# A change to a kernel

A Trainium2 kernel in Tile. Each change is traced through the code before it is run; then its result is given, and at the end why.

## The inputs

From the reference program:

~~~python
D_MODEL = 1024
BATCH = 1
SEQ = 512
DEPTH = 2
CHUNK = 64
N_META = 16
Q_BLOCK = 128
DIFF_HEADS = 4
DIFF_HEAD_DIM = 64
DIFF_V_DIM = 2 * DIFF_HEAD_DIM
FOX_HEADS = 8
FOX_HEAD_DIM = 64
DIFF_QK_W = DIFF_HEADS * 2 * DIFF_HEAD_DIM
DIFF_V_W = DIFF_HEADS * DIFF_V_DIM
FOX_W = FOX_HEADS * FOX_HEAD_DIM
EVEN_IN_W = 2 * DIFF_QK_W + DIFF_V_W + 3 * FOX_W + FOX_HEADS
EVEN_MIX_W = DIFF_V_W + FOX_W
RET_HEADS = 4
RET_QK_DIM = D_MODEL // RET_HEADS
RET_V_DIM = 2 * RET_QK_DIM
RET_QK_W = RET_HEADS * RET_QK_DIM
RET_V_W = RET_HEADS * RET_V_DIM
RET_IN_W = 2 * RET_QK_W + 2 * RET_V_W
D_FF = 4 * D_MODEL
N_EVEN = (DEPTH + 1) // 2
N_ODD = DEPTH // 2
DEEPNORM_ALPHA = (2 * DEPTH) ** 0.25
DEEPNORM_BETA = (8 * DEPTH) ** -0.25
LN_EPS = 1e-5
RMS_EPS = 1e-6
kernel_name = "hybrid_diff_fox_retention_deepnorm"
F32 = jnp.float32
_drawn_inputs = setup_inputs
def setup_inputs(seed: int = 0) -> dict:
    key = jax.random.key(seed)
    ks = jax.random.split(key, 13)
    def nrm(k, shape, scale):
        return jax.random.normal(k, shape, F32) * scale
    beta = DEEPNORM_BETA
    x = nrm(ks[0], (BATCH, SEQ, D_MODEL), 1.0)
    meta_tokens = nrm(ks[1], (N_META, D_MODEL), 1.0)
    even_col_scale = jnp.concatenate([
        jnp.ones((2 * DIFF_QK_W,), F32), jnp.full((DIFF_V_W,), beta, F32),
        jnp.ones((2 * FOX_W,), F32), jnp.full((FOX_W,), beta, F32),
        jnp.ones((FOX_HEADS,), F32)])
    even_w_in = nrm(ks[2], (N_EVEN, D_MODEL, EVEN_IN_W), D_MODEL ** -0.5) * even_col_scale
    even_f_bias = jnp.linspace(1.0, 6.0, FOX_HEADS, dtype=F32) + nrm(ks[3], (N_EVEN, FOX_HEADS), 0.1)
    diff_lambda = nrm(ks[4], (N_EVEN, 4, DIFF_HEAD_DIM), 0.1)
    diff_subln_g = 1.0 + nrm(ks[5], (N_EVEN, DIFF_V_DIM), 0.02)
    even_w_out = nrm(ks[6], (N_EVEN, EVEN_MIX_W, D_MODEL), EVEN_MIX_W ** -0.5 * beta)
    ret_col_scale = jnp.concatenate([
        jnp.ones((2 * RET_QK_W,), F32), jnp.full((RET_V_W,), beta, F32), jnp.ones((RET_V_W,), F32)])
    ret_w_in = nrm(ks[7], (N_ODD, D_MODEL, RET_IN_W), D_MODEL ** -0.5) * ret_col_scale
    ret_w_out = nrm(ks[8], (N_ODD, RET_V_W, D_MODEL), RET_V_W ** -0.5 * beta)
    ln_g = 1.0 + nrm(ks[9], (DEPTH, 2, D_MODEL), 0.02)
    ln_b = nrm(ks[10], (DEPTH, 2, D_MODEL), 0.02)
    ffn_w1 = nrm(ks[11], (DEPTH, D_MODEL, D_FF), D_MODEL ** -0.5 * beta)
    ffn_w2 = nrm(ks[12], (DEPTH, D_FF, D_MODEL), D_FF ** -0.5 * beta)
    return {"x": x, "meta_tokens": meta_tokens, "even_w_in": even_w_in, "even_f_bias": even_f_bias,
            "diff_lambda": diff_lambda, "diff_subln_g": diff_subln_g, "even_w_out": even_w_out,
            "ret_w_in": ret_w_in, "ret_w_out": ret_w_out, "ln_g": ln_g, "ln_b": ln_b,
            "ffn_w1": ffn_w1, "ffn_w2": ffn_w2}
def setup_inputs(seed=0):
    import zlib
    import numpy as np
    out = dict(_drawn_inputs(seed))
    spreads = {}
    factors = {'diff_lambda': 24.458, 'diff_subln_g': 8.0, 'even_f_bias': 3.433}
    for name, (base, spread) in spreads.items():
        noise = np.random.default_rng([zlib.crc32(name.encode()), seed]).standard_normal(out[name].shape)
        drawn = base * np.exp(spread * noise) if base else spread * noise
        out[name] = __import__('jax').numpy.asarray(drawn.astype(out[name].dtype))
    for name, factor in factors.items():
        out[name] = (out[name] * factor).astype(out[name].dtype)
    return out
~~~

## The kernel

This version passes the check below.

~~~python
import math
from contextlib import ExitStack
import concourse.bass as bass
import concourse.tile as tile
from concourse import mybir
from concourse._compat import with_exitstack
F32 = mybir.dt.float32
F32R = mybir.dt.float32r
AF = mybir.ActivationFunctionType
ALU = mybir.AluOpType
AX = mybir.AxisListType
P = 128
D = 1024
KT = D // P
SEQ = 512
META = 16
L = SEQ + META
HALF = L // 2
STACK = 6 * META
CHUNK = 64
DIFF_HEADS = 4
FOX_HEADS = 8
RET_HEADS = 4
DFF = 4096
NG = 4
ALPHA = math.sqrt(2.0)
LAM_INIT = 0.8 - 0.6 * math.exp(0.0)
LN_EPS = 1e-5
RMS_EPS = 1e-6
BIG = 1.0e30
SQ_SCALE = 2.0 ** -40
N_STAG = 6
N_PRE = 3
LAST_SPLIT = 256
AHEAD = 4
MEAN_AT, VAR_AT = 0, 2
GROUP = 2
RET_GROUP = 2
RET_VAR = 0
ON_ACT = 1
DLAG = 1
FLAG = 1
GATE = mybir.DependencyInfo(mybir.DependencyClass.NoSync, mybir.DependencyReason.SCHED_ONLY)
def weight_plan():
    plan = []
    qa, ka, va, qb, kb, vb = (512 * i for i in range(6))
    def wide(name, c0):
        for kk in range(4):
            plan.append(("B", name, 0, 256 * kk, c0))
    def tall(name, c0, r0=0):
        plan.append(("A", name, 0, r0, c0))
    wide("even_w_in", va)
    for p in range(8):
        q0, k0 = (qa + P * p, ka + P * p) if p < 4 else (qb + P * (p - 4), kb + P * (p - 4))
        if p == 4:
            wide("even_w_in", vb)
        tall("even_w_in", q0)
        tall("even_w_in", k0)
    for f in range(KT):
        tall("even_w_out", P * f)
    def mlp(layer):
        def up(g, f):
            plan.append(("A", "ffn_w1", layer, 0, D * g + P * f))
        def down(g, f):
            plan.append(("A", "ffn_w2", layer, D * g, P * f))
        for f in range(8):
            up(0, f)
        for g in range(NG):
            if g + 1 < NG:
                up(g + 1, 0)
                up(g + 1, 1)
            for f in range(KT):
                down(g, f)
            if g + 1 < NG:
                for f in range(2, 8):
                    up(g + 1, f)
    mlp(0)
    def ret_qk(h):
        for base in (0, 1024):
            for t in range(2):
                tall("ret_w_in", base + 256 * h + P * t)
    ret_qk(0)
    for h in range(RET_HEADS):
        wide("ret_w_in", 2048 + 512 * h)
        for t in range(4):
            tall("ret_w_in", 4096 + 512 * h + P * t)
        if h + 1 < RET_HEADS:
            ret_qk(h + 1)
        if h % 2:
            for c in range(4):
                for g in (h - 1, h):
                    plan.append(("C", "ret_w_out", 0, 512 * g, 256 * c))
    mlp(1)
    return plan
@with_exitstack
def kernel_body(
    ctx: ExitStack,
    tc: tile.TileContext,
    x: bass.AP,
    w: bass.AP,
    wfb: bass.AP,
    fbias: bass.AP,
    lamv: bass.AP,
    subln: bass.AP,
    lnp: bass.AP,
    c_nb: bass.AP,
    c_fm: bass.AP,
    c_rd: bass.AP,
    c_rm: bass.AP,
    c_id: bass.AP,
    c_mb: bass.AP,
    c_sel: bass.AP,
    c_e4: bass.AP,
    out: bass.AP,
):
    nc = tc.nc
    act, dve, pe = nc.scalar, nc.vector, nc.tensor
    plan = weight_plan()
    cpool = ctx.enter_context(tc.tile_pool(name="cpool", bufs=1))
    upool = ctx.enter_context(tc.tile_pool(name="upool", bufs=44))
    rpool = ctx.enter_context(tc.tile_pool(name="rpool", bufs=3))
    spool = ctx.enter_context(tc.tile_pool(name="spool", bufs=64))
    ps_mm = ctx.enter_context(tc.tile_pool(name="ps_mm", bufs=2, space=bass.MemoryType.PSUM))
    ps_s = ctx.enter_context(tc.tile_pool(name="ps_s", bufs=4, space=bass.MemoryType.PSUM))
    def both(dt=F32, name="u"):
        return upool.tile([P, 2, L], dt, tag="u", name=name)
    def two(dt=F32, name="u"):
        t = both(dt, name)
        return t[:, 0, :], t[:, 1, :]
    def flat(dt, name):
        return both(dt, name).rearrange("p a b -> p (a b)")[:, :1024]
    def bank(name="bank"):
        return ps_s.tile([P, 512], F32, tag="s", name=name)
    def two_banks(name="mm"):
        return ps_mm.tile([P, 2, 512], F32, tag="mm", name=name)
    def small(shape, name="sm"):
        return spool.tile(shape, F32, tag="sm", name=name)
    def f(t):
        return t.bitcast(F32)
    def dup(t, n):
        return t.rearrange("p (o n) -> p o n", o=1).broadcast_to([P, 2, n])
    def use_log_exp(after=None):
        if after is None:
            act.preload_act_table_set("natural_log_exp_and_others")
        else:
            with tc.issue_after(after.ins):
                act.preload_act_table_set("natural_log_exp_and_others")
    queue = {"next": 0, "used": 0, "ready": [], "open": None}
    marks = {}
    def prepare():
        i = queue["next"]
        if i == len(plan):
            return
        queue["next"] += 1
        raw = rpool.tile([P, 1024], F32, tag="raw", name="raw")
        load = nc.sync.dma_start(out=raw, in_=w[i])
        if i - AHEAD in marks:
            tc.add_manual_dep(load.ins, marks[i - AHEAD], GATE, reason="weights on time")
        wh, wl = flat(F32R, "wh"), flat(F32R, "wl")
        act.copy(out=wh, in_=raw)
        dve.tensor_tensor(out=wl, in0=raw, in1=f(wh), op=ALU.subtract)
        queue["ready"].append((wh, wl))
    def weights(kind, ahead=2):
        while queue["next"] < min(len(plan), queue["used"] + 1 + ahead):
            prepare()
        assert plan[queue["used"]][0] == kind
        queue["open"] = queue["used"]
        queue["used"] += 1
        wh, wl = queue["ready"].pop(0)
        k, n = {"A": (8, P), "B": (2, 512), "C": (4, 256)}[kind]
        return tuple(t.rearrange("p (k n) -> p k n", k=k, n=n) for t in (wh, wl))
    PASSES = ((0, 0), (0, 1), (1, 0))
    def product(outs, pairs, lo=0, hi=None):
        hi = len(pairs) if hi is None else hi
        for k in range(lo, hi):
            lhs, rhs = pairs[k]
            for i, (a, b) in enumerate(PASSES):
                for dst, sel in outs:
                    mm = pe.matmul(dst, lhsT=lhs[a], rhs=sel(rhs[b]), start=k == 0 and i == 0,
                                   stop=k == len(pairs) - 1 and i == 2)
                    if queue["open"] is not None:
                        marks[queue["open"]] = mm.ins.name
                        queue["open"] = None
    def cols(c0, n):
        return lambda t: t[:, c0:c0 + n]
    def stationary(wt, k):
        return [wt[0][:, k, :], wt[1][:, k, :]]
    def dense_parts(wt, xs, span):
        c0, n = span
        pairs = [[stationary(wt, k), xs[k]] for k in range(len(xs))]
        if n == L:
            ps = two_banks()
            outs = [(ps[:, 0, :HALF], cols(0, HALF)), (ps[:, 1, :HALF], cols(HALF, HALF))]
            return ps[:, :, :HALF], outs, pairs
        ps = bank()
        return ps[:, :n], [(ps[:, :n], cols(c0, n))], pairs
    def dense(wt, xs, span):
        ps, outs, pairs = dense_parts(wt, xs, span)
        product(outs, pairs)
        return ps
    def dense_steps(wt, xs, span, size, done):
        ps, outs, pairs = dense_parts(wt, xs, span)
        for lo in range(0, len(pairs), size):
            product(outs, pairs, lo, lo + size)
            if lo + size < len(pairs):
                yield
        done(ps)
    def run_all(steps):
        for _ in steps:
            pass
    def on(t, span):
        c0, n = span
        v = t[:, c0:c0 + n]
        if n == L:
            v = v.rearrange("p (a b) -> p a b", a=2)
        return v
    ident = cpool.tile([P, P], F32, name="ident")
    ones = cpool.tile([P, P], F32, name="ones")
    lnp_sb = cpool.tile([P, 4, 2, KT], F32, name="lnp_sb")
    sub_sb = cpool.tile([P, 1], F32, name="sub_sb")
    lam = cpool.tile([P, 1], F32, name="lam")
    fb_sb = cpool.tile([FOX_HEADS, 1], F32, name="fb_sb")
    mb_sb = cpool.tile([META, 16, META], F32, name="mb_sb")
    sm_d = cpool.tile([META, 8, META], F32, name="sm_d")
    sm_f = cpool.tile([META, 8, META], F32, name="sm_f")
    e4_sb = cpool.tile([P, 4, 4], F32, name="e4_sb")
    wfb_sb = cpool.tile([P, KT, FOX_HEADS], F32, name="wfb_sb")
    wfb_h = cpool.tile([P, KT, FOX_HEADS], F32R, name="wfb_h")
    hm = cpool.tile([P, KT, STACK], F32R, name="hm")
    km = cpool.tile([P, 2, 2, STACK], F32R, name="km")
    wfb_l = cpool.tile([P, KT, FOX_HEADS], F32R, name="wfb_l")
    FULL = (0, L)
    use_log_exp()
    def split(src, dst=None, rows=slice(0, P), n=L):
        src = src[:, :n]
        h, l = dst or two(F32R, "s")
        act.copy(out=h[rows, :n], in_=src)
        dve.tensor_tensor(out=l[rows, :n], in0=src, in1=f(h)[rows, :n], op=ALU.subtract)
        return h, l
    def split_span(ps, span, scale=1.0, dst=None):
        h, l = dst or two(F32R, "s")
        act.activation(out=on(h, span), in_=ps, func=AF.Copy, scale=scale)
        if scale == 1.0:
            dve.tensor_tensor(out=on(l, span), in0=ps, in1=on(f(h), span), op=ALU.subtract)
        else:
            dve.scalar_tensor_tensor(out=on(l, span), in0=ps, scalar=scale, in1=on(f(h), span),
                                     op0=ALU.mult, op1=ALU.subtract)
        return h, l
    xs = []
    for j in range(KT // 2):
        raw = both(F32, "xf")
        for i in range(2):
            nc.sync.dma_start(out=raw[:, i, :], in_=x[2 * j + i])
        for i in range(2):
            xs.append(split(raw[:, i, :]))
        prepare()
    lv_sb, b4_sb = two(F32, "lv_b4")
    lv_sb = lv_sb[:, :256].rearrange("p (a b) -> p a b", a=4)
    b4_sb = b4_sb[:, :512].rearrange("p (a b) -> p a b", a=4)
    sel = two(F32, "sel") + two(F32, "sel")[:1]
    nb = two(F32, "nb") + two(F32, "nb")
    fm = two(F32, "fm")[0]
    dve.memset(ones, 1.0)
    def load_constants():
        for h in range(DIFF_HEADS):
            nc.sync.dma_start(out=nb[h], in_=c_nb[h])
        nc.sync.dma_start(out=mb_sb, in_=c_mb)
        nc.sync.dma_start(out=lv_sb, in_=lamv)
        nc.sync.dma_start(out=ident, in_=c_id)
        nc.sync.dma_start(out=wfb_sb, in_=wfb)
        nc.sync.dma_start(out=fb_sb, in_=fbias)
        for j in range(3):
            nc.sync.dma_start(out=sel[j][0:FOX_HEADS, :512], in_=c_sel[j])
        nc.sync.dma_start(out=fm, in_=c_fm)
        nc.sync.dma_start(out=e4_sb, in_=c_e4[:, :16].rearrange("p (a b) -> p a b", a=4))
        nc.sync.dma_start(out=b4_sb[0:4], in_=c_e4[0:4, 16:].rearrange("p (a b) -> p a b", a=4))
        nc.sync.dma_start(out=sub_sb, in_=subln)
        nc.sync.dma_start(out=lnp_sb, in_=lnp)
    def split_stack(src, low, n):
        t = two(F32R, "st")[0]
        act.copy(out=t[:STACK, :n], in_=src)
        rows = slice(32 * low, 32 * low + 32)
        dve.tensor_tensor(out=t[rows, :n], in0=src[rows, :], in1=f(t)[rows, :n], op=ALU.subtract)
        return t
    BLOCKS = [(META + P * t, P) for t in range(4)] + [(0, META)]
    def value_block(xs, wts, t, dst=None):
        c0, n = BLOCKS[t]
        ps = bank("v_ps")
        for k in range(KT):
            for i, (a, b) in enumerate(PASSES):
                pe.matmul(ps[:n, :], lhsT=xs[k][b][:, c0:c0 + n], rhs=wts[k // 2][a][:, k % 2, :],
                          start=k == 0 and i == 0, stop=k == KT - 1 and i == 2)
        return split(ps[:n, :], dst=dst, rows=slice(0, n), n=512)
    def meta_value_block(wts):
        ps = bank("v_ps")
        for k in range(KT):
            for a in range(2):
                pe.matmul(ps[:STACK, :], lhsT=hm[:, k, :], rhs=wts[k // 2][a][:, k % 2, :], start=k == 0 and a == 0,
                          stop=k == KT - 1 and a == 1)
        return split_stack(ps[:STACK, :], 2, 512)
    def value_streamed(xs):
        accs = [bank("v_ps") for _ in range(4)] + [two_banks("vm_ps")[:, 0, :]]
        for k in range(KT):
            if k % 2 == 0:
                wt = weights("B", ahead=3)
            for t, (c0, n) in enumerate(BLOCKS):
                for i, (a, b) in enumerate(PASSES):
                    pe.matmul(accs[t][:n, :], lhsT=xs[k][b][:, c0:c0 + n], rhs=wt[a][:, k % 2, :],
                              start=k == 0 and i == 0, stop=k == KT - 1 and i == 2)
        return [split(accs[t][:n, :], rows=slice(0, n), n=512) for t, (c0, n) in enumerate(BLOCKS)]
    va = value_streamed(xs)
    load_constants()
    def q_steps(size, into):
        return dense_steps(weights("A"), xs, FULL, size,
                           lambda ps: into.append(split_span(ps, FULL, scale=-0.125)))
    def k_steps(size, into):
        return dense_steps(weights("A"), xs, FULL, size, lambda ps: into.append(split_span(ps, FULL)))
    def lam_terms():
        prod = two(F32, "prod")[0][:, :64]
        dots = [small([P, 1], "dot") for _ in range(2)]
        for i in range(2):
            dve.tensor_tensor_reduce(out=prod, in0=lv_sb[:, 2 * i, :], in1=lv_sb[:, 2 * i + 1, :], scale=1.0,
                                     scalar=0.0, op0=ALU.mult, op1=ALU.add, accum_out=dots[i])
            act.activation(out=dots[i], in_=dots[i], func=AF.Exp)
        dve.scalar_tensor_tensor(out=lam, in0=dots[0], scalar=LAM_INIT, in1=dots[1], op0=ALU.add, op1=ALU.subtract)
    R8 = slice(0, FOX_HEADS)
    def forget_sums():
        act.copy(out=wfb_h, in_=wfb_sb)
        dve.tensor_tensor(out=wfb_l, in0=wfb_sb, in1=f(wfb_h), op=ALU.subtract)
        ps = two_banks("fb_ps")
        product([(ps[R8, 0, :HALF], cols(0, HALF)), (ps[R8, 1, :HALF], cols(HALF, HALF))],
                [((wfb_h[:, k, :], wfb_l[:, k, :]), xs[k]) for k in range(KT)])
        z, e, t, r = (v[R8] for v in two(F32, "fz") + two(F32, "ft"))
        dve.tensor_scalar(out=z.rearrange("p (a b) -> p a b", a=2), in0=ps[R8, :, :HALF], scalar1=fb_sb,
                          scalar2=None, op0=ALU.add)
        dve.scalar_tensor_tensor(out=e, in0=z, scalar=-1.0, in1=z, op0=ALU.mult, op1=ALU.max)
        act.activation(out=e, in_=e, func=AF.Exp, scale=-1.0)
        dve.tensor_scalar(out=t, in0=e, scalar1=1.0, scalar2=None, op0=ALU.add)
        dve.tensor_scalar(out=r, in0=t, scalar1=-1.0, scalar2=None, op0=ALU.add)
        dve.tensor_tensor(out=e, in0=e, in1=r, op=ALU.subtract)
        act.activation(out=t, in_=t, func=AF.Ln)
        act.activation(out=r, in_=t, func=AF.Exp, scale=-1.0)
        dve.tensor_tensor(out=e, in0=e, in1=r, op=ALU.mult)
        dve.tensor_tensor(out=t, in0=t, in1=e, op=ALU.add)
        dve.scalar_tensor_tensor(out=z, in0=z, scalar=0.0, in1=t, op0=ALU.min, op1=ALU.subtract)
        dve.memset(r, 1.0)
        cum = two(F32, "cum")[0][R8]
        dve.tensor_tensor_scan(out=cum, data0=r, data1=z, initial=0.0, op0=ALU.mult, op1=ALU.add)
        one = two(F32R, "one")[0]
        act.copy(out=one[R8], in_=r)
        return [t[R8] for t in split(cum, rows=R8)] + [one[R8]]
    def forget_rows(srcs):
        selr = two(F32R, "selr") + two(F32R, "selr")[:1]
        for j in range(3):
            act.copy(out=selr[j][R8, :512], in_=sel[j][R8, :512])
        table = []
        for g in range(2):
            sides = two(F32R, "rows")
            for side in range(2):
                ps = two_banks("rows_ps")
                m = 2 * g + side
                for b in range(2):
                    for j in range(3):
                        pe.matmul(ps[:, b, :HALF], lhsT=selr[j][R8, P * m:P * m + P],
                                  rhs=srcs[j][:, b * HALF:b * HALF + HALF], start=j == 0, stop=j == 2)
                act.copy(out=on(sides[side], FULL), in_=ps[:, :, :HALF])
            table.append(sides)
        return table
    def score_tile(q, k, rows, i, bias, fox, e):
        keys, c0 = META + P * (i + 1), META + P * i
        segs = [(0, keys)] if keys <= 512 else [(0, HALF), (HALF, HALF)]
        init = 3.0e38
        for k0, n in segs:
            ps = bank("s_ps")
            ops = [(q[a][rows, c0:c0 + P], k[b][rows, k0:k0 + n]) for a, b in PASSES]
            if fox is not None:
                (fq, fk), base = fox
                ops.append((fq[base:base + 32, c0:c0 + P], fk[base:base + 32, k0:k0 + n]))
            for j, (lhs, rhs) in enumerate(ops):
                pe.matmul(ps[:, :n], lhsT=lhs, rhs=rhs, start=j == 0, stop=j == len(ops) - 1)
            off = P * (3 - i) + k0
            low = small([P, 1], "low")
            dve.tensor_tensor_reduce(out=e[:, k0:k0 + n], in0=ps[:, :n], in1=bias[:, off:off + n], scale=1.0,
                                     scalar=init, op0=ALU.add, op1=ALU.min, accum_out=low)
            init = low
        s = small([P, 1], "sum")
        act.activation(out=e, in_=e, func=AF.Exp, bias=init, scale=-1.0, accum_out=s)
        return s
    def key_tiles(tiles):
        return [tiles[0][:, :META + P], tiles[0][:, META + P:2 * META + 3 * P], tiles[1][:, :META + 3 * P], tiles[2]]
    def meta_scores(q, k, rows, fox, slot, into):
        ps = bank("sm_ps")
        ops = [(q[a][rows, :META], k[b][rows, :META]) for a, b in PASSES]
        if fox is not None:
            (fq, fk), base = fox
            ops.append((fq[base:base + 32, :META], fk[base:base + 32, :META]))
        for j, (lhs, rhs) in enumerate(ops):
            pe.matmul(ps[:META, :META], lhsT=lhs, rhs=rhs, start=j == 0, stop=j == len(ops) - 1)
        dve.tensor_tensor(out=into[:, slot % 8, :], in0=ps[:META, :META], in1=mb_sb[:, slot, :], op=ALU.add)
    def turn(ps_list):
        banks = [[(0, i) for i in range(4)], [(1, 1), (1, 2), (1, 3), (3, 3)], [(2, 2), (2, 3)]]
        turned = []
        for blocks in banks:
            ps = bank("t_ps")
            for c, (j, i) in enumerate(blocks):
                pe.transpose(out=ps[:, P * c:P * c + P], in_=ps_list[i][:, META + P * j:META + P * j + P],
                             identity=ident)
            n = P * len(blocks)
            turned.append(split(ps[:, :n], n=n))
        ps = bank("t_ps")
        for i in range(4):
            pe.transpose(out=ps[:META, P * i:P * i + P], in_=ps_list[i][:, :META], identity=ident)
        turned.append(split(ps[:META, :512], rows=slice(0, META), n=512))
        return turned
    def mix_values(turned, v, vc0, ps):
        spans = [(0, 0, P, 0, 512, 0), (1, 1, P, 0, 384, 128), (2, 2, P, 0, 256, 256), (1, 3, P, 384, 128, 384),
                 (3, 4, META, 0, 512, 0)]
        stacked = not isinstance(v[4], tuple)
        if stacked:
            spans = spans[:4]
        for s, (src, blk, rows, s0, n, o0) in enumerate(spans):
            for i, (a, b) in enumerate(PASSES):
                pe.matmul(ps[:, o0:o0 + n], lhsT=v[blk][a][:rows, vc0:vc0 + P], rhs=turned[src][b][:rows, s0:s0 + n],
                          start=s == 0 and i == 0, stop=s == 4 and i == 2)
        if stacked:
            pe.matmul(ps, lhsT=v[4][:STACK, vc0:vc0 + P], rhs=turned[3][:STACK, :512], start=False, stop=True)
    os_ = [None] * KT
    od_t = [both(F32, "od") for _ in range(2)]
    od = [od_t[h // 2][:, h % 2, :] for h in range(4)]
    def diff_scores(h, q, k, filler):
        pools = [two(F32, "e") for _ in range(3)]
        maps = [key_tiles([t[m] for t in pools]) for m in range(2)]
        sums = {}
        def finish(i):
            e0, e1 = maps[0][i], maps[1][i]
            r0, r1 = small([P, 1], "r"), small([P, 1], "r")
            dve.reciprocal(out=r1, in_=sums[i, 1])
            if ON_ACT:
                dve.tensor_tensor(out=r1, in0=r1, in1=lam, op=ALU.mult)
                act.activation(out=e1, in_=e1, func=AF.Copy, scale=r1)
            else:
                dve.tensor_scalar(out=e1, in0=e1, scalar1=r1, scalar2=lam, op0=ALU.mult, op1=ALU.mult)
            dve.reciprocal(out=r0, in_=sums[i, 0])
            dve.scalar_tensor_tensor(out=e0, in0=e0, scalar=r0, in1=e1, op0=ALU.mult, op1=ALU.subtract)
        for i in range(4):
            for m in (1, 0):
                sums[i, m] = score_tile(q, k, slice(64 * m, 64 * m + 64), i, nb[h], None, maps[m][i])
                if m == DLAG and i:
                    finish(i - 1)
            next(filler, None)
        finish(3)
        for m in range(2):
            meta_scores(q, k, slice(64 * m, 64 * m + 64), None, 2 * h + m, sm_d)
        return maps[0]
    def diff_mix(h, turned):
        ps = bank("o_ps")
        mix_values(turned, va, P * h, ps)
        act.copy(out=od[h][:, META:], in_=ps)
    def meta_softmax(s, n):
        mn, sm, rs = (small([META, 8], nm)[:, :n] for nm in ("mmn", "msm", "mrs"))
        wide = lambda t: t.rearrange("p (a o) -> p a o", o=1).broadcast_to([META, n, META])
        dve.tensor_reduce(out=mn, in_=s, axis=AX.X, op=ALU.min)
        dve.tensor_tensor(out=s, in0=s, in1=wide(mn), op=ALU.subtract)
        act.activation(out=s, in_=s, func=AF.Exp, scale=-1.0)
        dve.tensor_reduce(out=sm, in_=s, axis=AX.X, op=ALU.add)
        dve.reciprocal(out=rs, in_=sm)
        dve.tensor_tensor(out=s, in0=s, in1=wide(rs), op=ALU.mult)
    def meta_turn(p, n):
        ps = bank("mt_ps")
        for i in range(n):
            pe.transpose(out=ps[:META, META * i:META * i + META], in_=p[:, i, :], identity=ident[:META, :META])
        return split(ps[:META, :META * n], rows=slice(0, META), n=META * n)
    def diff_meta_probs():
        meta_softmax(sm_d, 8)
        pairs = sm_d.rearrange("p (h m) k -> p h m k", m=2)
        dve.tensor_scalar(out=pairs[:, :, 1, :], in0=pairs[:, :, 1, :], scalar1=lam[:META], scalar2=None, op0=ALU.mult)
        pm = two(F32, "pm")[0][:META, :64].rearrange("p (a b) -> p a b", a=4)
        dve.tensor_tensor(out=pm, in0=pairs[:, :, 0, :], in1=pairs[:, :, 1, :], op=ALU.subtract)
        return pm
    def diff_meta_mix(pm):
        pt = meta_turn(pm, 4)
        ps = bank("mo_ps")
        for h in range(4):
            for i, (a, b) in enumerate(PASSES):
                pe.matmul(ps[:, META * h:META * h + META], lhsT=va[4][a][:META, P * h:P * h + P],
                          rhs=pt[b][:META, META * h:META * h + META], start=i == 0, stop=i == 2)
        for j in range(2):
            act.copy(out=od_t[j][:, :, :META],
                     in_=ps[:, 2 * META * j:2 * META * j + 2 * META].rearrange("p (a b) -> p a b", a=2))
    R4 = slice(0, 4)
    def diff_squares():
        sqs = [both(F32, "sq") for _ in range(2)]
        for sq, od in zip(sqs, od_t):
            dve.tensor_scalar(out=sq, in0=od, scalar1=2.0 ** 100, scalar2=-2.0 ** 100, op0=ALU.min, op1=ALU.max)
            act.activation(out=sq, in_=sq, func=AF.Square, scale=SQ_SCALE)
        return sqs
    def diff_power(sqs):
        ms = two_banks("ms_ps")
        for j, sq in enumerate(sqs):
            for i in range(2):
                h = 2 * j + i
                for b in range(2):
                    pe.matmul(ms[R4, b, :HALF], lhsT=e4_sb[:, h, :], rhs=sq[:, i, b * HALF:b * HALF + HALF],
                              start=h == 0, stop=h == 3)
        m, k, r, u = (v[R4] for v in two(F32, "m4") + two(F32, "r4"))
        dve.tensor_scalar(out=m.rearrange("p (a b) -> p a b", a=2), in0=ms[R4, :, :HALF], scalar1=2.0 ** 60,
                          scalar2=RMS_EPS * SQ_SCALE * SQ_SCALE, op0=ALU.min, op1=ALU.add)
        dve.tensor_scalar(out=k, in0=m, scalar1=2.0 ** 41, scalar2=None, op0=ALU.is_lt)
        use_log_exp(act.activation(out=u, in_=m, func=AF.Sqrt))
        dve.reciprocal(out=r, in_=u)
        newton(r, m, u)
        dve.tensor_tensor(out=r, in0=r, in1=k, op=ALU.mult)
        dve.tensor_scalar(out=sub_sb, in0=sub_sb, scalar1=(1.0 - LAM_INIT) * SQ_SCALE, scalar2=None, op0=ALU.mult)
        return r
    def diff_norm(r):
        for h in range(4):
            bc = two_banks("bc_ps")
            for b in range(2):
                pe.matmul(bc[:, b, :HALF], lhsT=b4_sb[R4, h, :], rhs=r[:, b * HALF:b * HALF + HALF],
                          start=True, stop=True)
            dve.scalar_tensor_tensor(out=on(od[h], FULL), in0=on(od[h], FULL), scalar=sub_sb, in1=bc[:, :, :HALF],
                                     op0=ALU.mult, op1=ALU.mult)
            os_[h] = split(od[h])
    def newton(r, v, u):
        dve.tensor_tensor(out=u, in0=r, in1=r, op=ALU.mult)
        dve.tensor_tensor(out=u, in0=u, in1=v, op=ALU.mult)
        dve.tensor_scalar(out=u, in0=u, scalar1=-0.5, scalar2=1.5, op0=ALU.mult, op1=ALU.add)
        dve.tensor_tensor(out=r, in0=r, in1=u, op=ALU.mult)
    def fox_scores(h, q, k, filler):
        rows = slice(64 * (h % 2), 64 * (h % 2) + 64)
        fox = (fox_rows[h // 4], 32 * (h % 4))
        es = key_tiles(two(F32, "e") + two(F32, "e")[:1])
        def finish(i, s):
            r = small([P, 1], "r")
            dve.reciprocal(out=r, in_=s)
            dve.tensor_scalar(out=es[i], in0=es[i], scalar1=r, scalar2=None, op0=ALU.mult)
        for i in range(4):
            s = score_tile(q, k, rows, i, fm, fox, es[i])
            if FLAG:
                if i:
                    finish(i - 1, last)
                last = s
            else:
                finish(i, s)
            next(filler, None)
        if FLAG:
            finish(3, last)
        meta_scores(q, k, rows, fox, 8 + h, sm_f)
        return es
    def fox_mix(h, turned):
        rows = slice(64 * (h % 2), 64 * (h % 2) + 64)
        if h % 2 == 0:
            os_[4 + h // 2] = two(F32R, "o")
        dh, dl = os_[4 + h // 2]
        ps = bank("o_ps")
        mix_values(turned, vb, P * (h // 2), ps)
        act.copy(out=dh[rows, META:], in_=ps[rows, :])
        dve.tensor_tensor(out=dl[rows, META:], in0=ps[rows, :], in1=f(dh)[rows, META:], op=ALU.subtract)
    def fox_meta(h0, h1):
        n = h1 - h0
        p = sm_f[:, h0:h1, :]
        meta_softmax(p, n)
        pt = meta_turn(p, n)
        ps = bank("mo_ps")
        for h in range(h0, h1):
            c = META * (h - h0)
            for i, (a, b) in enumerate(PASSES):
                pe.matmul(ps[:, c:c + META], lhsT=vb[4][a][:META, P * (h // 2):P * (h // 2) + P],
                          rhs=pt[b][:META, c:c + META], start=i == 0, stop=i == 2)
        for h in range(h0, h1):
            rows = slice(64 * (h % 2), 64 * (h % 2) + 64)
            dh, dl = os_[4 + h // 2]
            src = ps[rows, META * (h - h0):META * (h - h0) + META]
            act.copy(out=dh[rows, :META], in_=src)
            dve.tensor_tensor(out=dl[rows, :META], in0=src, in1=f(dh)[rows, :META], op=ALU.subtract)
    sums = forget_sums()
    got = []
    run_all(q_steps(8, got))
    run_all(k_steps(8, got))
    lam_terms()
    def chain(*steps):
        for part in steps:
            yield from part()
    def qk_filler(size, into):
        return chain(lambda: q_steps(size, into), lambda: (yield_once()), lambda: k_steps(size, into))
    def yield_once():
        yield
    def value_filler(bw, into):
        for t in range(4):
            into.append(value_block(xs, bw, t))
            yield
    waiting = None
    bw, vb = None, []
    for h in range(4):
        q, k = got
        got = []
        if h < 3:
            filler = qk_filler(4, got)
            if h == 0:
                next(filler)
        else:
            bw = [weights("B") for _ in range(4)]
            filler = value_filler(bw, vb)
        es = diff_scores(h, q, k, filler)
        run_all(filler)
        if waiting is not None:
            diff_mix(h - 1, waiting)
        if h == 1:
            fox_rows = forget_rows(sums)
        waiting = turn(es)
    pm = diff_meta_probs()
    vb.append(value_block(xs, bw, 4))
    bw = None
    diff_mix(3, waiting)
    waiting = None
    diff_meta_mix(pm)
    sqs = diff_squares()
    run_all(q_steps(8, got))
    r4 = diff_power(sqs)
    run_all(k_steps(8, got))
    sqs = None
    y_t = []
    early = []
    for h in range(8):
        if h % 2 == 0:
            q, k = got
            got = []
        if h < 6:
            filler = (q_steps if h % 2 == 0 else k_steps)(2, got)
        else:
            if h == 6:
                for j in range(KT // 2):
                    t = both(F32, "y")
                    for i in range(2):
                        nc.sync.dma_start(out=t[:, i, :], in_=x[2 * j + i])
                    y_t.append(t)
            parts = dense_parts(weights("A"), os_[:6] + [None] * 2, FULL)
            early.append(parts)
            def some(parts):
                for lo in (0, 2, 4):
                    product(parts[1], parts[2], lo, lo + 2)
                    yield
            filler = some(parts)
        es = fox_scores(h, q, k, filler)
        run_all(filler)
        if waiting is not None:
            fox_mix(h - 1, waiting)
        if h == 4:
            fox_meta(0, 4)
        if h == 0:
            diff_norm(r4)
        waiting = turn(es)
    q = k = got = nb = fm = fox_rows = xs = None
    fox_mix(7, waiting)
    waiting = None
    fox_meta(4, 8)
    va = vb = None
    y = [y_t[k // 2][:, k % 2, :] for k in range(KT)]
    def rsqrt_of(ps, n, scale, eps_col):
        (r, v), (u, _) = ((a[:, :n], b[:, :n]) for a, b in (two(F32, "rs"), two(F32, "ru")))
        dve.tensor_scalar(out=v, in0=ps[:, :n], scalar1=scale, scalar2=(LN_EPS, RMS_EPS)[eps_col],
                          op0=ALU.mult, op1=ALU.add)
        act.activation(out=r, in_=v, func=AF.Ln)
        act.activation(out=r, in_=r, func=AF.Exp, scale=-0.5)
        newton(r, v, u)
        return r
    def sum_rows(acc, n):
        ps = bank("sum_ps")
        pe.matmul(ps[:, :n], lhsT=ones, rhs=acc[:, :n], start=True, stop=True)
        return ps
    def tile_sum(tiles, n):
        acc = tiles[0]
        for t in tiles[1:]:
            dve.tensor_tensor(out=acc, in0=acc, in1=t, op=ALU.add)
        dve.tensor_tensor(out=acc[:, 0, :], in0=acc[:, 0, :], in1=acc[:, 1, :], op=ALU.add)
        return acc[:, 0, :]
    def layer_norm(span, li, hs, final=False):
        c0, n = span
        ys = [t[:, :, c0:c0 + n] for t in y_t]
        acc = both(F32, "acc")[:, :, :n]
        dve.tensor_tensor(out=acc, in0=ys[0], in1=ys[1], op=ALU.add)
        yield
        dve.tensor_tensor(out=acc, in0=acc, in1=ys[2], op=ALU.add)
        yield
        dve.tensor_tensor(out=acc, in0=acc, in1=ys[3], op=ALU.add)
        acc = tile_sum([acc], n)
        yield
        mu = dup(sum_rows(acc, n)[:, :n], n)
        sqs = []
        total = bank("sum_ps") if final else None
        for j, t in enumerate(ys):
            dve.scalar_tensor_tensor(out=t, in0=mu, scalar=-1.0 / D, in1=t, op0=ALU.mult, op1=ALU.add)
            sq = both(F32, "sq")[:, :, :n]
            act.activation(out=sq, in_=t, func=AF.Square)
            sqs.append(sq)
            if final:
                for i in range(2):
                    pe.matmul(total[:, :n], lhsT=ones, rhs=sq[:, i, :], start=j == 0 and i == 0, stop=j == 3 and i == 1)
        if not final:
            acc = tile_sum(sqs, n)
            yield
            total = sum_rows(acc, n)
        else:
            yield
        r = dup(rsqrt_of(total, n, 1.0 / D, 0), n)
        for j, t in enumerate(ys):
            dve.tensor_tensor(out=t, in0=t, in1=r, op=ALU.mult)
            for i in range(2):
                k = 2 * j + i
                g, b = lnp_sb[:, li, 0, k:k + 1], lnp_sb[:, li, 1, k:k + 1]
                if hs is not None:
                    act.activation(out=hs[j][0][:, i, c0:c0 + n], in_=t[:, i, :], func=AF.Identity, bias=b, scale=g)
                if final and i:
                    dve.tensor_scalar(out=t[:, i, :], in0=t[:, i, :], scalar1=g, scalar2=b, op0=ALU.mult, op1=ALU.add)
                else:
                    act.activation(out=t[:, i, :], in_=t[:, i, :], func=AF.Identity, bias=b, scale=g)
                if hs is None:
                    nc.sync.dma_start(out=out[k][:, c0 - META:c0 - META + n], in_=t[:, i, :])
            if hs is not None:
                hh, hl = (v[:, :, c0:c0 + n] for v in hs[j])
                dve.tensor_tensor(out=hl, in0=t, in1=f(hh), op=ALU.subtract)
                if li == 1 and c0 == 0:
                    for i, v in enumerate((hh, hl)):
                        dst = hm[:, 2 * j:2 * j + 2, :].rearrange("p k (c a n) -> p k c a n", c=3, a=2)
                        act.copy(out=dst[:, :, :, i, :], in_=f(v)[:, :, :META].rearrange(
                            "p k (o n) -> p k o n", o=1).broadcast_to([P, 2, 3, META]))
    def new_hidden():
        tiles = [(both(F32R, "hh"), both(F32R, "hl")) for _ in range(KT // 2)]
        return tiles, [(tiles[k // 2][0][:, k % 2, :], tiles[k // 2][1][:, k % 2, :]) for k in range(KT)]
    def step(norm, times=1):
        for _ in range(times):
            next(norm, None)
    def interleave(runs, norm):
        for i, run in enumerate(runs):
            run(i)
            if i in (0, 3):
                step(norm)
        step(norm)
    def tail(jobs, full, a, b, norm):
        skip = KT - len(jobs)
        n = KT - N_STAG
        for get, run in jobs[:n - skip]:
            run(get(), full)
        held = [(get(), run) for get, run in jobs[n - skip:]]
        first, second = norm(a), norm(b)
        for i, (wt, run) in enumerate(held):
            run(wt, a)
            if i < N_PRE:
                prepare()
            if i + n in (3, 5, 7):
                step(first)
        def later(i):
            held[i][1](held[i][0], b)
            if i + N_PRE < len(held):
                prepare()
            if i + n in (3, 5, 7):
                step(second)
        interleave([later] * len(held), first)
        return second
    def together(held, xs, span, norm=None):
        parts = [dense_parts(wt, xs, span) for wt, _ in held]
        for j in range(KT // 2):
            for _, outs, pairs in parts:
                product(outs, pairs, 2 * j, 2 * j + 2)
            if norm is not None and j == MEAN_AT:
                step(norm)
        for (_, put), (ps, _, _) in zip(held, parts):
            put(ps, span)
    def begin(jobs, xs, a, b, norm):
        held = [(get(), put) for get, put in jobs]
        together(held[:GROUP], xs, a, norm)
        for i in range(GROUP, len(held)):
            together(held[i:i + 1], xs, a)
            if i == VAR_AT:
                step(norm)
        step(norm)
        together(held[:GROUP], xs, b)
        for i in range(len(held)):
            if i >= GROUP:
                together(held[i:i + 1], xs, b)
            prepare()
    def add_into(y, scale):
        def put(ps, span):
            if scale is None:
                dve.tensor_tensor(out=on(y, span), in0=on(y, span), in1=ps, op=ALU.add)
            else:
                dve.scalar_tensor_tensor(out=on(y, span), in0=on(y, span), scalar=scale, in1=ps,
                                         op0=ALU.mult, op1=ALU.add)
        return put
    def job(xs, put, kind="A"):
        return (lambda: weights(kind), lambda wt, span: put(dense(wt, xs, span), span))
    H1, H2 = (0, HALF), (HALF, HALF)
    E1, E2 = (META, LAST_SPLIT), (META + LAST_SPLIT, SEQ - LAST_SPLIT)
    S_FULL, S1, S2 = (META, SEQ), (META, SEQ // 2), (META + SEQ // 2, SEQ // 2)
    def squared(dst):
        def put(ps, span):
            r, s = two(F32, "relu")
            n = span[1]
            a = r[:, :n].rearrange("p (a b) -> p a b", a=2) if n == L else r[:, :n]
            act.activation(out=a, in_=ps, func=AF.Relu)
            gh, gl = (t[:, span[0]:span[0] + n] for t in dst)
            act.activation(out=gh, in_=r[:, :n], func=AF.Square)
            dve.tensor_tensor(out=s[:, :n], in0=r[:, :n], in1=r[:, :n], op=ALU.mult)
            dve.tensor_tensor(out=gl, in0=s[:, :n], in1=f(gh), op=ALU.subtract)
        return put
    def mlp(hs, full, a, b, norm, gs):
        for g in range(NG):
            nxt = []
            def up(into, upto):
                while len(into) < upto:
                    dst = two(F32R, "g")
                    get, run = job(hs, squared(dst))
                    run(get(), full)
                    into.append(dst)
            up(gs, 8)
            if g + 1 < NG:
                up(nxt, 2)
            jobs = [job(gs, add_into(y[k], ALPHA if g == 0 else None)) for k in range(KT)]
            if g + 1 < NG:
                for get, run in jobs:
                    run(get(), full)
                up(nxt, 8)
            else:
                return tail(jobs, full, a, b, norm)
            gs = nxt
    def mlp_start(hs, a, b, norm):
        gs = [two(F32R, "g") for _ in range(N_STAG)]
        begin([(lambda: weights("A"), squared(d)) for d in gs], hs, a, b, norm)
        return gs
    ht, hs = new_hidden()
    for k, (ps, outs, pairs) in enumerate(early):
        for i in (6, 7):
            pairs[i][1] = os_[i]
        product(outs, pairs, 6, 8)
        add_into(y[k], ALPHA)(ps, FULL)
    early = ps = outs = pairs = None
    norm = tail([job(os_, add_into(y[k], ALPHA)) for k in range(2, KT)], FULL, H1, H2,
                lambda span, t=ht: layer_norm(span, 0, t))
    os_ = None
    gs = mlp_start(hs, H1, H2, norm)
    ht, h2 = new_hidden()
    norm = mlp(hs, FULL, H1, H2, lambda span, t=ht: layer_norm(span, 1, t), gs)
    gs = None
    hs = h2
    def ret_consts(h):
        d, m = two(F32, "rd")
        nc.sync.dma_start(out=d[:, :512], in_=c_rd[h])
        nc.sync.dma_start(out=m[:STACK, :512], in_=c_rm[h])
        return d, m
    def ret_qk():
        dst = [two(F32R, "qk") for _ in range(4)]
        for t in range(4):
            span = S_FULL if t < 2 else FULL
            split_span(dense(weights("A"), hs, span), span, dst=dst[t])
        return dst[:2], dst[2:]
    def ret_start(norm):
        dst = [two(F32R, "qk") for _ in range(4)]
        aw = [weights("A") for _ in range(4)]
        bw = [weights("B") for _ in range(4)]
        v = [None] * 5
        held = [(aw[t], lambda ps, span, t=t: split_span(ps, span, dst=dst[t])) for t in range(4)]
        q1 = (META, HALF - META)
        together(held[:2], hs, q1, norm)
        together(held[2:], hs, H1)
        if RET_VAR == 0:
            step(norm)
        v[0] = value_block(hs, bw, 0)
        if RET_VAR == 1:
            step(norm)
        v[4] = meta_value_block(bw)
        step(norm)
        together(held[:RET_GROUP], hs, H2)
        together(held[RET_GROUP:], hs, H2)
        return dst[:2], dst[2:], v, bw
    def ret_scores(q, k, d, m):
        banks = [[(META, P, 0, 512)], [(META + P, P, P, 384), (META + 3 * P, P, 3 * P, P)],
                 [(META + 2 * P, P, 2 * P, 256)], [(0, STACK, 0, 512)]]
        turned = []
        for t in range(2):
            for a in range(2):
                act.copy(out=km[:, t, a, :].rearrange("p (c n) -> p c n", n=META), in_=f(k[t][a])[:, :META].rearrange(
                    "p (o n) -> p o n", o=1).broadcast_to([P, STACK // META, META]))
        for bi, blocks in enumerate(banks):
            s = two(F32, "s")[0]
            used = 0
            for k0, rows, q0, n in blocks:
                ps = bank("s_ps")
                i = 0
                for t in range(2):
                    for a, b in PASSES:
                        pe.matmul(ps[:rows, :n], lhsT=k[t][a][:, k0:k0 + rows] if bi < 3 else km[:, t, a, :],
                                  rhs=q[t][b][:, META + q0:META + q0 + n], start=i == 0, stop=i == 5)
                        i += 1
                src = m if bi == 3 else d
                dve.tensor_tensor(out=s[:rows, used:used + n], in0=ps[:rows, :n], in1=src[:rows, :n], op=ALU.mult)
                used += n
            turned.append(split(s, n=used) if bi < 3 else split_stack(s[:STACK, :used], 1, used))
        return turned
    def ret_values(turned, v):
        os_, sqs = [], []
        for j in range(2):
            o, sq = both(F32, "o")[:, :, :512], both(F32, "sq")[:, :, :512]
            for i in range(2):
                ps = bank("o_ps")
                mix_values(turned, v, P * (2 * j + i), ps)
                act.copy(out=o[:, i, :], in_=ps)
            act.activation(out=sq, in_=o, func=AF.Square)
            os_.append(o)
            sqs.append(sq)
        return os_, sqs
    def ret_gate(os_, sqs):
        acc = tile_sum(sqs, 512)
        gates = [both(F32, "gate")[:, :, :512] for _ in range(2)]
        for e in range(4):
            ps = dense(weights("A"), hs, S_FULL)
            silu = act.activation(out=gates[e // 2][:, e % 2, :], in_=ps, func=AF.Silu)
            if e == 0:
                use_log_exp(silu)
                r = dup(rsqrt_of(sum_rows(acc, 512), 512, 1.0 / 512, 1), 512)
                for o in os_:
                    dve.tensor_tensor(out=o, in0=o, in1=r, op=ALU.mult)
        use_log_exp(silu)
        ys = []
        for g, o in zip(gates, os_):
            dve.tensor_tensor(out=g, in0=g, in1=o, op=ALU.mult)
            yh, yl = both(F32R, "yh")[:, :, :512], both(F32R, "yl")[:, :, :512]
            act.copy(out=yh, in_=g)
            dve.tensor_tensor(out=yl, in0=g, in1=f(yh), op=ALU.subtract)
            ys += [(yh[:, i, :], yl[:, i, :]) for i in range(2)]
        return ys
    def out_jobs(ys, scale):
        held = []
        def out_job(c):
            t, j = c // 2, c % 2
            def get():
                if len(held) == t:
                    held.append([weights("C") for _ in range(2)])
                return held[t]
            def run(wts, span):
                c0, n = span
                ps = bank()
                pairs = [(stationary([p[:, :, P * j:P * j + P] for p in wts[i // 4]], i % 4), ys[i]) for i in range(8)]
                product([(ps[:, :n], cols(c0 - META, n))], pairs)
                add_into(y[c], scale)(ps[:, :n], span)
            return get, run
        return [out_job(c) for c in range(KT)]
    consts = ret_consts(0)
    q, k, v, bw = ret_start(norm)
    ys = []
    for h in range(RET_HEADS):
        if h:
            bw = [weights("B") for _ in range(4)]
            v = [None] * 5
        for t in range(5):
            if t == (0 if h == 2 else 2 if h == 0 else 1):
                turned = ret_scores(q, k, *consts)
            if v[t] is None:
                v[t] = value_block(hs, bw, t) if t < 4 else meta_value_block(bw)
        bw = None
        outs = ret_values(turned, v)
        turned = v = None
        ys += ret_gate(*outs)
        outs = None
        if h + 1 < RET_HEADS:
            consts = ret_consts(h + 1)
            q, k = ret_qk()
        if h % 2:
            jobs = out_jobs(ys, ALPHA if h == 1 else None)
            ys = []
            if h == 1:
                for get, run in jobs:
                    run(get(), S_FULL)
            else:
                ht, h2 = new_hidden()
                norm = tail(jobs, S_FULL, S1, S2, lambda span, t=ht: layer_norm(span, 2, t))
    jobs = None
    hs = h2
    ys = None
    gs = mlp_start(hs, S1, S2, norm)
    norm = mlp(hs, S_FULL, E1, E2, lambda span: layer_norm(span, 3, None, span is E2), gs)
    step(norm, 3)
def kernel(**inputs):
    import numpy as np
    import concourse.bacc as bacc
    from concourse.bass_utils import run_bass_kernel_spmd
    given = {k: np.asarray(v) for k, v in inputs.items()}
    f32 = np.float32
    x = np.concatenate([given["meta_tokens"], given["x"][0]], axis=0)
    tiles = []
    for kind, name, layer, r0, c0 in weight_plan():
        kt, n = {"A": (8, 128), "B": (2, 512), "C": (4, 256)}[kind]
        block = given[name][layer][r0:r0 + 128 * kt, c0:c0 + n]
        tiles.append(block.reshape(kt, 128, n).transpose(1, 0, 2).reshape(128, 1024))
    p = np.arange(P)[:, None]
    col = np.arange(L)[None, :]
    q_pos = META + 384 + p
    dist = np.abs(q_pos - col).astype(np.float64)
    hidden = (col + CHUNK - META) // CHUNK > (q_pos + CHUNK - META) // CHUNK
    slopes = 2.0 ** (-8.0 * np.arange(1, DIFF_HEADS + 1) / DIFF_HEADS)
    c_nb = np.stack([np.where(hidden, BIG, s * dist) for s in slopes])
    c_fm = np.where(col > q_pos, BIG, 0.0)
    log_gamma = np.log1p(-(2.0 ** (-5.0 - np.arange(RET_HEADS))))
    i = np.arange(512)[None, :]
    c_rd = np.stack([np.where(p // CHUNK > i // CHUNK, 0.0, np.exp(lg * np.abs(i - p)) / 16.0) for lg in log_gamma])
    m = np.arange(META)[:, None]
    c_rm = np.stack([np.tile(np.exp(lg * (i + META - m)) / 16.0, (STACK // META, 1)) for lg in log_gamma])
    mi, mj = np.arange(META)[:, None], np.arange(META)[None, :]
    c_mb = np.zeros((META, 16, META))
    for h in range(DIFF_HEADS):
        c_mb[:, 2 * h] = c_mb[:, 2 * h + 1] = slopes[h] * np.abs(mi - mj)
    c_mb[:, 8:] = np.where(mj > mi, BIG, 0.0)[:, None, :]
    c_sel = np.zeros((3, FOX_HEADS, 4, P))
    for h in range(FOX_HEADS):
        g, base = h // 4, 32 * (h % 4)
        c_sel[0, h, 2 * g, base] = -1.0
        c_sel[1, h, 2 * g, base + 1] = -1.0
        c_sel[2, 0, 2 * g, base + 2:base + 4] = 1.0
        c_sel[2, 0, 2 * g + 1, base:base + 2] = 1.0
        c_sel[0, h, 2 * g + 1, base + 2] = 1.0
        c_sel[1, h, 2 * g + 1, base + 3] = 1.0
    c_e4 = np.zeros((P, 16 + 4 * P))
    for h in range(4):
        c_e4[:, 5 * h] = 1.0 / P
        c_e4[h, 16 + P * h:16 + P * h + P] = 1.0
    layout = {
        "x": np.ascontiguousarray(x.T).reshape(KT, P, L),
        "w": np.stack(tiles),
        "wfb": given["even_w_in"][0][:, 3072:].reshape(KT, P, FOX_HEADS).transpose(1, 0, 2),
        "fbias": given["even_f_bias"][0].reshape(FOX_HEADS, 1),
        "lamv": np.broadcast_to(given["diff_lambda"][0], (P, 4, 64)),
        "subln": given["diff_subln_g"][0].reshape(P, 1),
        "lnp": np.stack([given["ln_g"].reshape(4, KT, P), given["ln_b"].reshape(4, KT, P)], axis=1).transpose(3, 0, 1, 2),
        "c_nb": c_nb.astype(f32),
        "c_fm": c_fm.astype(f32),
        "c_rd": c_rd.astype(f32),
        "c_rm": c_rm.astype(f32),
        "c_id": np.eye(P, dtype=f32),
        "c_mb": c_mb.astype(f32),
        "c_sel": c_sel.reshape(3, FOX_HEADS, 512).astype(f32),
        "c_e4": c_e4.astype(f32),
    }
    nc = bacc.Bacc("TRN2", target_bir_lowering=False, num_devices=1)
    arrays, args = {}, []
    for name, a in layout.items():
        a = np.ascontiguousarray(a)
        arrays[f"in_{name}"] = a
        args.append(nc.dram_tensor(f"in_{name}", a.shape, mybir.dt.from_np(a.dtype), kind="ExternalInput").ap())
    args.append(nc.dram_tensor("out", (KT, P, SEQ), F32, kind="ExternalOutput").ap())
    with tile.TileContext(nc, schedule_with_timeline_sim=True) as tc:
        kernel_body(tc, *args)
    r = run_bass_kernel_spmd(nc, [arrays], core_ids=[0])
    got = r.results[0]["out"].reshape(D, SEQ)
    return np.ascontiguousarray(got.T).reshape(1, SEQ, D)
~~~

## The check

Each version is built for the chip and then run in the instruction-level simulator with its race detector on. The run must end, and the outputs must be finite and agree with the reference within bounds. A version can fail by a data race, a semaphore race, a deadlock, NaN or inf, wrong values, a read of memory that it has not written, or a refusal by the build. The simulator fills memory that was never written with NaN and refuses most reads of bytes that still belong to an earlier tile. Tile gives a tile its slot at its first write; tiles of one tag take their slots in the order in which the code first writes them, while other ready work may be reordered; a deadlock over slots is found when the kernel is built. The race detector takes semaphore waits and drains, with what follows from them, as order. Queue order serves between TensorE's matmuls and transposes, except in the row-tile case below; on another engine it does not order a compute instruction's write after an earlier compute instruction's read, whatever the distance. It also counts as data races, when nothing orders them, two engines on one PSUM bank and 32-partition quadrant, reads included; two matmuls from different row tiles of one tiling mode into one bank and quadrant; and two Pool instructions in which different Q7 cores both read or both write the same 16 partitions, the cores being counted from each operand's start partition. A wait on an engine's compute instruction covers its earlier compute instructions. Most reads of SBUF or PSUM bytes last written under another tensor's name are refused, padding included.

## Change 1, to the kernel above

~~~diff
--- before.py
+++ after.py
@@ -37,6 +37,7 @@
 GROUP = 2
 RET_GROUP = 2
 RET_VAR = 0
+WIDE = 6
 ON_ACT = 1
 DLAG = 1
 FLAG = 1
@@ -397,16 +398,25 @@
         for j, (lhs, rhs) in enumerate(ops):
             pe.matmul(ps[:META, :META], lhsT=lhs, rhs=rhs, start=j == 0, stop=j == len(ops) - 1)
         dve.tensor_tensor(out=into[:, slot % 8, :], in0=ps[:META, :META], in1=mb_sb[:, slot, :], op=ALU.add)
-    def turn(ps_list):
+    def turn(ps_list, wide=True):
         banks = [[(0, i) for i in range(4)], [(1, 1), (1, 2), (1, 3), (3, 3)], [(2, 2), (2, 3)]]
-        turned = []
-        for blocks in banks:
-            ps = bank("t_ps")
+        def flip(ps, blocks):
             for c, (j, i) in enumerate(blocks):
                 pe.transpose(out=ps[:, P * c:P * c + P], in_=ps_list[i][:, META + P * j:META + P * j + P],
                              identity=ident)
-            n = P * len(blocks)
-            turned.append(split(ps[:, :n], n=n))
+        turned = []
+        if wide:
+            ps = two_banks("t_ps")
+            h, l = (both(F32R, "turned")[:, :, :512] for _ in range(2))
+            for b in range(2):
+                flip(ps[:, b, :], banks[b])
+            act.copy(out=h, in_=ps)
+            dve.tensor_tensor(out=l, in0=ps, in1=f(h), op=ALU.subtract)
+            turned = [(h[:, b, :], l[:, b, :]) for b in range(2)]
+        for blocks in banks[len(turned):]:
+            ps = bank("t_ps")
+            flip(ps, blocks)
+            turned.append(split(ps, n=P * len(blocks)))
         ps = bank("t_ps")
         for i in range(4):
             pe.transpose(out=ps[:META, P * i:P * i + P], in_=ps_list[i][:, :META], identity=ident)
@@ -607,7 +617,7 @@
             diff_mix(h - 1, waiting)
         if h == 1:
             fox_rows = forget_rows(sums)
-        waiting = turn(es)
+        waiting = turn(es, h < WIDE)
     pm = diff_meta_probs()
     vb.append(value_block(xs, bw, 4))
     bw = None
~~~

### Trace

1. The diff, hunk by hunk.
- Hunk 1 adds `WIDE = 6`.
- Hunk 2 gives `turn` the argument `wide=True` and moves the transposes into `flip`. When wide, block lists 0 and 1 go into one `two_banks("t_ps")` tile (pool `ps_mm`, tag "mm", 2 slots of 2 banks). The high and low parts go into two `both` tiles (tag "u", 44 slots). Block list 2 still uses `bank` (tag "s", 4 slots), now as `split(ps, n=...)`.
- Hunk 3 passes `h < WIDE` in the diff loop. The call `turn(es)` in the fox loop is untouched.

2. Which calls are wide? In the diff loop h runs 0 to 3, so `h < 6` is true every time. The fox loop still reads `waiting = turn(es)`, which takes the default `wide=True`. All 12 calls are therefore wide, fox heads 6 and 7 included, and `WIDE` limits nothing.

3. Does every read cover written bytes only? `banks[0]` and `banks[1]` have 4 blocks each, so `flip(ps[:, b, :], ...)` writes columns 0 to 511 of both banks on 128 partitions. `act.copy(out=h, in_=ps)` reads [128, 2, 512], all written. `h` and `l` are `[:, :, :512]` of [128, 2, 528] tiles, so the shapes match. `mix_values` reads `turned[0]` at 0:512, `turned[1]` at 0:384 and 384:512, and `turned[2]` at 0:256. For list 2, `split` begins with `src = src[:, :n]` and n = 256, which is exactly the two transposed blocks. `banks[len(turned):]` is evaluated once, as `banks[2:]`, so the order in `turned` stays 0, 1, 2, meta.

4. Are the operands legal? Each transpose writes 128 fp32 columns at offset 0, 128, 256 or 384 inside one bank. The subtraction has one PSUM input, `in0=ps`, and one SBUF input, `f(h)`. The Trainium skill page "PSUM — Partial Sum Buffer" limits a VectorE instruction to one tensor input from PSUM, and that limit is met. The Trainium skill page "Advanced Engine Details and Errata" states that trn2 can read several PSUM banks in one instruction. The subtraction reads `h`, which the ScalarE copy writes, so the two engines' reads of `ps` are ordered by that dependency.

5. Does tag "u" grow? Before the change, three `split` calls and the meta `split` took 4 tiles per turn. After it, `h`, `l`, the list 2 `split` and the meta `split` also take 4. All four are read by the same `mix_values` as before, so the live count of tag "u" does not rise.

6. Tag "mm" in the diff loop has 2 slots. At h = 0 the filler's `q_steps` and `k_steps` each take one `two_banks` tile through `dense_parts` with n == L. Each ends with `done(ps)`, which is `split_span`. `run_all(filler)` finishes both before `turn`, so their readers precede the "t_ps" tile and do not depend on it. At h = 1, `forget_rows` takes four "rows_ps" tiles, each read by its own `act.copy` at once. At h = 3 the value filler uses only `bank`. In every trip "t_ps" finds a slot whose release needs nothing later, and its own release needs only the copy and the subtraction.

7. Tag "mm" in the fox loop, h = 0 to 5. The filler takes one tile and releases it at `split_span`. At h = 0, `diff_norm` takes four "bc_ps" tiles, each consumed by the next `scalar_tensor_tensor`. At each `turn` both slots are free or about to be, so these six trips go through.

8. Fox h = 6. The line `parts = dense_parts(weights("A"), os_[:6] + [None] * 2, FULL)` makes an "mm" tile, called E0 here, and appends it to `early`. `some(parts)` writes it with `product(parts[1], parts[2], lo, lo + 2)` for lo = 0, 2, 4. E0 has no reader until after the loop, at `product(outs, pairs, 6, 8)` and `add_into(y[k], ALPHA)(ps, FULL)`. It therefore holds one slot. The wide `turn` at h = 6 writes its tile, T6, into the other slot, and T6 is released after its copy and subtraction. The count is 2 of 2, which still works.

9. Fox h = 7. A second `dense_parts` makes E1, first written by the filler inside `fox_scores`. It takes the slot T6 freed, and it is also held until after the loop. Then `waiting = turn(es)` asks for `two_banks("t_ps")`, called T7. Tiles of one tag are first written in code order, so the order is E0, T6, E1, T7, and T7 cannot slip ahead of E1. At the first write of T7, both slots belong to E0 and E1.

10. Can E0 or E1 be released without T7? Each release needs its `add_into`, which reads `ps` after `product(outs, pairs, 6, 8)`. That product uses `pairs[i][1] = os_[i]` for i in (6, 7). The tile `os_[7]` is `os_[4 + h // 2]` for h = 6 and 7. Its rows 64 to 127 are written by `fox_mix(7, waiting)`, through `act.copy(out=dh[rows, META:], in_=ps[rows, :])`. That `ps` comes from `mix_values(turned, vb, ...)`, which reads `turned[0]` and `turned[1]`, the `h` and `l` copied out of T7. The chain is closed: T7 needs a slot, the slot needs `add_into` on E0 or E1, that needs all of `os_[7]`, and `os_[7]` needs T7. It is a data dependency, so no reordering of ready work breaks it.

11. Why the earlier version had no such cycle: its `turn` used only `bank("t_ps")` from tag "s", so the two held "mm" tiles were never asked to give way. Enlarging by chance is excluded too, since `ps_mm` has `bufs=2` and the two pools together fill 2 × 2 + 4 = 8 banks.

12. Remaining places. The retention part builds `turned` in `ret_scores` and does not call `turn`, so it is unaffected. Tag "s" now takes 2 tiles per turn instead of 4, which eases that pool. No semaphore is written by hand and no wait is removed.

13. Weighing. Coverage, shapes, operands and the "u" count close in steps 3 to 5, and tag "mm" is sufficient up to fox h = 6. At fox h = 7 a third live "mm" tile is required while two slots are held by tiles whose release depends on it. This holds on every schedule, and a slot deadlock is found when the kernel is built, before any value is computed. The forecast is a deadlock over the "mm" slots.

Verdict before the run: it deadlocks (chance of passing: 2 in 100).

### Result

The version deadlocked.

~~~text
DeadlockException: Deadlock detected!
Tile raw_3367 (needed by I-3368, InstDMACopy from kernel.py::157) is waiting for a slot of tag 'raw' (without tag= or offset=, a tile's tag is its name) of pool 'rpool' (bufs=3); all of that tag's slots are held by raw_3349, raw_3355, raw_3361.
Tile t_ps_3232 (needed by I-3235, InstMatmult from kernel.py::405) is waiting for a slot of tag 'mm' of pool 'ps_mm' (bufs=2); all of that tag's slots are held by mm_2962, mm_3113.
If the tiles on a line above must be live at the same time, raise bufs= for their tag or give some of them another tag.
  line 1059, in kernel: with tile.TileContext(nc, schedule_with_timeline_sim=True) as tc:
~~~

## Trying a fix

Steps 9 and 10 found it, and step 2 names the untouched call `turn(es)`: `t_ps_3232` is T7, and `mm_2962` and `mm_3113` are E0 and E1, holding both slots of `bufs=2`. The `raw` line is likely a stall behind the same cycle.

~~~diff
--- before.py
+++ after.py
@@ -660,5 +660,5 @@
         if h == 0:
             diff_norm(r4)
-        waiting = turn(es)
+        waiting = turn(es, h < WIDE)
     q = k = got = nb = fm = fox_rows = xs = None
     fox_mix(7, waiting)
~~~

Fox heads 6 and 7 now turn through three `bank` tiles as before the change, so E0 and E1 can keep both "mm" slots until `add_into`. Diff heads 0 to 3 and fox heads 0 to 5 stay wide, with at most two live "mm" tiles. Tag "u" still takes 4 tiles per turn. What remains is a second fault hidden behind the deadlock, such as a two-bank access or tag "u" order; the shapes and coverage recounted make that unlikely. Chance of passing: 92 in 100.

The patched version passed the check.

The run confirms that narrow turns at fox heads 6 and 7 clear the deadlock and that no second fault was behind it; the patched version was not run on a chip. The patch cures the fault for the check. It gives up the wide turn at two of 12 calls. The forecast's "three `bank` tiles as before the change" is short by one: the meta block takes a fourth. In the diff loop `h < WIDE` is still always true.

## Why change 1 failed

The rule is the message's own: a tile waits while all slots of its tag are held. Before the change every PSUM tile of `turn` came from tag "s", and each was freed by its own `split`, so the tiles kept in `early` blocked nothing. The 'raw' line is likely a consequence: raw tiles are freed by the writes of `wh` and `wl`, which are tag "u" tiles written after the stalled `turned` tiles in code order.

On a chip. The build stops while the instructions are being ordered, so no program exists and nothing reaches a chip.

The trace in hindsight. Steps 9 and 10 decided it, and both hold. Step 2 named the call that had been left on its default. The message names two holders called mm, which fits step 8's claim that the wide turn at head 6 still gets a slot. By that count head 6 could have stayed wide. The patch narrows heads 6 and 7 together, so its run does not show that head 6 had to be narrowed. The trace did not foresee the 'raw' line, which went away with the cycle.

To carry over. When a change moves a tile to another pool tag, count the live tiles of that tag at every call site, including calls that take a default argument. Where all slots of that tag can be held when the new tile is first written, check whether every release depends on the new tile, through its data or through the order of first writes.
